# A change to a kernel

A Trainium2 kernel in raw Bass. Each change is traced through the code before it is run; then its result is given, and at the end why.

## The inputs

From the reference program:

~~~python
D_MODEL = 2048
BATCH = 1
SEQ = 256
DEPTH = 1
DEC_BATCH = 8
DEC_SEQ = 4
PAST_LEN = 1024
PAGE_SIZE = 128
ATTN_WIDTH = D_MODEL // 2
SSM_WIDTH = D_MODEL - ATTN_WIDTH
HEAD_DIM = 64
N_HEADS = ATTN_WIDTH // HEAD_DIM
N_KV_HEADS = 4
Q_PER_KV = N_HEADS // N_KV_HEADS
KV_WIDTH = N_KV_HEADS * HEAD_DIM
WINDOW = 128
BLOCK = 128
SSM_GROUP = 16
N_SSM_GROUPS = SSM_WIDTH // SSM_GROUP
STATE_DIM = 64
D_FF = 4 * D_MODEL
PROJ_WIDTH = ATTN_WIDTH + 2 * KV_WIDTH + SSM_WIDTH
EPS = 1e-6
NEG_INF = -1e30
DT_MIN = 1e-3
DT_MAX = 1e-1
kernel_name = 'hymba_swa_sink_s5_step'
_drawn_inputs = setup_inputs
def setup_inputs(seed: int = 0) -> dict:
    key = jax.random.key(seed)
    ks = jax.random.split(key, 32)
    f32 = jnp.float32
    nrm = lambda k, shape, s: jax.random.normal(k, shape, f32) * s
    gain = lambda k, shape: 1.0 + 0.05 * jax.random.normal(k, shape, f32)
    L = DEPTH
    G, P, H = N_SSM_GROUPS, STATE_DIM, SSM_GROUP
    a_im_base = math.pi * jnp.arange(P, dtype=f32)
    return {
        'x_prompt': nrm(ks[0], (BATCH, SEQ, D_MODEL), 1.0),
        'x_sample': nrm(ks[1], (DEC_BATCH, DEC_SEQ, D_MODEL), 1.0),
        'cache_k': nrm(ks[2], (L, DEC_BATCH, WINDOW, N_KV_HEADS, HEAD_DIM), 1.0),
        'cache_v': nrm(ks[3], (L, DEC_BATCH, WINDOW, N_KV_HEADS, HEAD_DIM), 1.0),
        'state_ssm_re': nrm(ks[4], (L, DEC_BATCH, G, P), 0.3),
        'state_ssm_im': nrm(ks[5], (L, DEC_BATCH, G, P), 0.3),
        'attn_norm_g': gain(ks[6], (L, D_MODEL)),
        'w_in': nrm(ks[7], (L, D_MODEL, PROJ_WIDTH), D_MODEL ** -0.5),
        'q_norm_g': gain(ks[8], (L, HEAD_DIM)),
        'k_norm_g': gain(ks[9], (L, HEAD_DIM)),
        'attn_sinks': nrm(ks[10], (L, N_HEADS), 1.0),
        'ssm_A_re': -0.5 + 0.01 * jax.random.normal(ks[11], (L, G, P), f32),
        'ssm_A_im': a_im_base + 0.01 * jax.random.normal(ks[12], (L, G, P), f32),
        'ssm_log_dt': jax.random.uniform(ks[13], (L, G), f32, math.log(DT_MIN), math.log(DT_MAX)),
        'ssm_B_re': nrm(ks[14], (L, G, P, H), (2 * H) ** -0.5),
        'ssm_B_im': nrm(ks[15], (L, G, P, H), (2 * H) ** -0.5),
        'ssm_C_re': nrm(ks[16], (L, G, H, P), (2 * P) ** -0.5),
        'ssm_C_im': nrm(ks[17], (L, G, H, P), (2 * P) ** -0.5),
        'ssm_D': nrm(ks[18], (L, SSM_WIDTH), 1.0),
        'w_glu': nrm(ks[19], (L, SSM_WIDTH, SSM_WIDTH), SSM_WIDTH ** -0.5),
        'b_glu': nrm(ks[20], (L, SSM_WIDTH), 0.01),
        'attn_out_g': gain(ks[21], (L, ATTN_WIDTH)),
        'ssm_out_g': gain(ks[22], (L, SSM_WIDTH)),
        'w_out': nrm(ks[23], (L, D_MODEL, D_MODEL), D_MODEL ** -0.5),
        'mlp_norm_g': gain(ks[24], (L, D_MODEL)),
        'w_mlp_up': nrm(ks[25], (L, D_MODEL, D_FF), D_MODEL ** -0.5),
        'w_mlp_down': nrm(ks[26], (L, D_FF, D_MODEL), D_FF ** -0.5),
    }
def setup_inputs(seed=0):
    import zlib
    import numpy as np
    out = dict(_drawn_inputs(seed))
    spreads = {}
    factors = {'q_norm_g': 2.949, 'ssm_A_re': 18.937, 'b_glu': 24.761}
    for name, (base, spread) in spreads.items():
        noise = np.random.default_rng([zlib.crc32(name.encode()), seed]).standard_normal(out[name].shape)
        drawn = base * np.exp(spread * noise) if base else spread * noise
        out[name] = __import__('jax').numpy.asarray(drawn.astype(out[name].dtype))
    for name, factor in factors.items():
        out[name] = (out[name] * factor).astype(out[name].dtype)
    return out
~~~

## The kernel

This version passes the check below. Parts that the changes do not touch are left out, as marked.

~~~python
from contextlib import ExitStack
import concourse.bass as bass
import numpy as np
from concourse import mybir
F32 = mybir.dt.float32
F32R = mybir.dt.float32r
ALU = mybir.AluOpType
ACT = mybir.ActivationFunctionType
AX = mybir.AxisListType
D_MODEL, SEQ, DEC_BATCH, DEC_SEQ = 2048, 256, 8, 4
ATTN_WIDTH = SSM_WIDTH = D_MODEL // 2
HEAD_DIM, N_KV_HEADS, Q_PER_KV, WINDOW = 64, 4, 4, 128
# ... lines 13 to 18 left out
P = 128
SAMPLE = DEC_BATCH * DEC_SEQ
TOK = SEQ + SAMPLE
KT = D_MODEL // P
QT = ATTN_WIDTH // P
PAIRS = N_GROUPS // 2
CHUNK = 16
NCHUNK = SEQ // CHUNK
MASKED = -1e30
STEP_K, STEP_N = 2, 512
STEP_COLS = STEP_K * STEP_N
OUTS = STEP_N // P
SLOTS = 4
GROUP_STEPS = KT // STEP_K
HALF_STEPS = GROUP_STEPS // 2
S_U0, S_KV, S_U1, S_Q0, S_Q1 = 0, 8, 16, 24, 32
S_WA = 40
S_GLU = S_WA + 4 * HALF_STEPS
S_WS = S_GLU + 2 * HALF_STEPS
S_MLP = S_WS + 4 * HALF_STEPS
# ... lines 39 to 52 stand in the diff
       ("up0", 1), ("up1", 1), ("rms_h", 1), ("up2", 1), ("up3", 1)]
)
UNIT = {name: i for i, (name, _) in enumerate(UNITS)}
N_UNITS = len(UNITS)
STEPS_AT_END = {"g_u0": S_KV, "g_kv": S_U1, "g_u1": S_Q0, "g_q0": S_Q1, "g_q1": S_WA}
for _g in range(4):
    STEPS_AT_END[f"wa{_g}"] = S_WA + HALF_STEPS * (_g + 1)
    STEPS_AT_END[f"ws{_g}"] = S_WS + HALF_STEPS * (_g + 1)
    STEPS_AT_END[f"up{_g}"] = S_MLP + GROUP_STEPS * (_g + 1)
    if _g < 2:
        STEPS_AT_END[f"glu{_g}"] = S_GLU + HALF_STEPS * (_g + 1)
def steps_at_end(unit):
    if unit < N_UNITS:
# ... lines 66 to 72 stand in the diff
SMALL = {}
def _small_columns():
    at = 0
    for name, width in (("g_in", KT), ("g_mlp", KT), ("g_attn", QT), ("g_ssm", QT), ("d_skip", QT),
                        ("b_glu", QT), ("g_q", 1), ("g_k", 1), ("sink_rows", 2),
                        ("sinks", N_HEADS), ("a_re", PAIRS), ("a_im", PAIRS), ("log_dt", PAIRS),
                        ("h0", 2 * PAIRS * DEC_BATCH), ("eps", 1)):
        SMALL[name] = slice(at, at + width)
        at += width
    return at
N_SMALL = _small_columns()
CONST = {"ident": slice(0, 128), "ones": slice(128, 256), "head_mean": slice(256, 384),
# ... lines 85 to 90 stand in the diff
    with ctx:
        place = [16512]
        def sb(name, cols, dt=F32, at=None):
            if at is None:
                at = place[0]
                place[0] += -(-4 * cols // 32) * 32
                assert place[0] <= 229344, place[0]
            return nc.alloc_sbuf_tensor_at(name, [P, cols], dt, offset=at), at
        def sem(name):
            return ctx.enter_context(nc.semaphore(name))
        T4 = OUTS * TOK
        w_raw, _ = sb("w_raw", SLOTS * STEP_COLS)
        w_hi, _ = sb("w_hi", SLOTS * STEP_COLS, F32R)
        w_lo, _ = sb("w_lo", SLOTS * STEP_COLS, F32R)
        h_t, _ = sb("h_t", KT * TOK)
        mov_a, at_a = sb("mov_a", KT * 2 * TOK, F32R)
        mov_b, at_b = sb("mov_b", KT * 2 * TOK, F32R)
        u_t, at_u = sb("u_t", QT * TOK)
        q_t, at_q = sb("q_t", QT * TOK)
# ... lines 110 to 127 stand in the diff
        b_bar, _ = sb("b_bar", 2 * 1024, at=at_c)
        states, _ = sb("states", 2 * 16 * TOK, at=at_b)
        v_cache, _ = sb("v_cache", DEC_BATCH * KV_WIDTH, at=at_bw)
        a_hi_end = at_a + 4 * QT * 2 * TOK
        k_cache, _ = sb("k_cache", 2 * DEC_BATCH * WINDOW, at=at_a)
        s_samp, _ = sb("s_samp", 4 * 160, at=at_a + 8192)
        pt_samp, _ = sb("pt_samp", 512, at=at_a + 8192 + 2560)
        pt_new, _ = sb("pt_new", 512, at=at_a + 8192 + 2560 + 2048)
        at_bias = at_a + 8192 + 2560 + 2048 + 2048
        sample_bias, _ = sb("sample_bias", 4 * SAMPLE_KEYS, at=at_bias)
        samp_o, _ = sb("samp_o", 2 * P, at=at_bias + 2560)
        q_blk, _ = sb("q_blk", 2 * DEC_BATCH * 32, at=a_hi_end + 6144 + 6144)
        disc, _ = sb("disc", 14 * PAIRS, at=at_sq)
        ssq_part, _ = sb("ssq_part", TOK, at=at_t1)
        last_1, _ = sb("last_1", 2 * 16 * 9, at=at_bw)
        s_head, _ = sb("s_head", 4 * 384, at=a_hi_end)
        pt_head, _ = sb("pt_head", 2 * 4 * 384, at=a_hi_end + 6144)
        t_b, _ = sb("t_b", 2 * T4, at=at_q)
        s_relu, _ = sb("s_relu", 2 * T4, at=at_u)
        psum = ctx.enter_context(nc.psum_tensor("psum", [P, 8, 512], F32))
# ... lines 148 to 153 left out
        a4 = mov_a[:, :].rearrange("p (k h t) -> p k h t", h=2, t=TOK)
# ... lines 155 to 157 left out
        u3 = u_t[:, :].rearrange("p (k t) -> p k t", t=TOK)
        q3 = q_t[:, :].rearrange("p (k t) -> p k t", t=TOK)
        kv3 = kv_t[:, :].rearrange("p (k t) -> p k t", t=TOK)
        v3 = v_tok[:, :].rearrange("p (k c) -> p k c", c=KV_WIDTH)
# ... lines 162 to 168 stand in the diff
        sq3 = sq[:, :].rearrange("p (k t) -> p k t", t=TOK)
        au3 = au[:, :].rearrange("p (k t) -> p k t", t=TOK)
        st4 = states[:, :].rearrange("p (r j t) -> p r j t", r=2, t=TOK)
        h0v = small[:, SMALL["h0"]].rearrange("p (r j n) -> p r j n", r=2, n=DEC_BATCH)
# ... lines 173 to 196 left out
        def banks(unit, n=OUTS, cols=TOK):
            b = 4 * (unit % 2)
            return psum[:, b:b + n, 0:cols]
        raw_loaded = [sem(f"raw_loaded{i}") for i in range(SLOTS)]
        x_loaded = [sem(f"x_loaded{i}") for i in range(4)]
        small_loaded = sem("small_loaded")
        const_loaded = sem("const_loaded")
# ... lines 204 to 210 left out
        lo_split = [sem(f"lo_split{i}") for i in range(SLOTS)]
        step_used = sem("step_used")
        psum_full = sem("psum_full")
        evacuated = [sem("evacuated_even"), sem("evacuated_odd")]
# ... lines 215 to 219 left out
        x_lo = sem("x_lo")
        x_squared = sem("x_squared")
        x_summed = sem("x_summed")
        rms_root = sem("rms_root")
        disc_arg = sem("disc_arg")
# ... lines 225 to 230 stand in the diff
        rsqrt_ready = sem("rsqrt_ready")
        k_ready = sem("k_ready")
        q_ready = sem("q_ready")
# ... lines 234 to 257 left out
        last_copied = sem("last_copied")
        q_blk_zero = sem("q_blk_zero")
        block = ctx.enter_context(nc.Block())
        def unit_free(pe, unit, past=0):
            if unit >= 2:
                pe.wait_ge(evacuated[unit % 2], past * 4 + evacuations(unit - 2))
        def unit_full(eng, unit, past=0):
            steps = steps_at_end(unit)
            if steps is None:
                eng.wait_ge(psum_full, small_units(unit))
            else:
                eng.wait_ge(step_used, past * BLOCK_STEPS + steps)
        def unit_read(eng, unit, past=0):
            eng.wait_ge(evacuated[unit % 2], past * 4 + evacuations(unit))
        @block.sync
        def _(sp):
            def load_step(n):
                if n >= SLOTS:
                    sp.wait_ge(lo_split[n % SLOTS], n // SLOTS)
                sp.dma_start(raw3[:, n % SLOTS, :], ins["w"][n, :, :]).then_inc(raw_loaded[n % SLOTS], 16)
            sp.dma_start(small[:, :], ins["small"][:, :]).then_inc(small_loaded, 16)
# ... lines 279 to 285 left out
            sp.dma_start(const[:, :], ins["const"][:, :]).then_inc(const_loaded, 16)
# ... lines 287 to 299 left out
            sp.wait_ge(k_ready, 1)
# ... lines 301 to 307 left out
            with sp.Fori(0, (N_STEPS - S_MLP) // SLOTS) as i:
                for s in range(SLOTS):
                    sp.wait_ge(lo_split[s], i + S_MLP // SLOTS)
# ... lines 311 to 313 left out
            for half, kept in enumerate((last_0, last_1)):
                sp.wait_ge(last_copied, half + 1)
# ... lines 316 to 322 left out
        def _(act):
            def hi_part(n, past=0):
                act.wait_ge(raw_loaded[n % SLOTS], past * (16 * BLOCK_STEPS // SLOTS) + (n // SLOTS + 1) * 16)
                if n >= SLOTS:
                    act.wait_ge(step_used, past * BLOCK_STEPS + n - SLOTS + 1)
                nc.scalar.activation(hi3[:, n % SLOTS, :], raw3[:, n % SLOTS, :], ACT.Copy) \
                    .then_inc(hi_split, 1)
            def hi_parts(steps, past=0):
                for n in steps:
                    hi_part(n, past)
            act.wait_ge(small_loaded, 16)
            nc.scalar.activation(disc3[:, DT, :], small[:, SMALL["log_dt"]], ACT.Exp).then_inc(disc_fun, 1)
            act.wait_ge(disc_arg, 1)
            nc.scalar.activation(disc3[:, MAG, :], disc3[:, AR, :], ACT.Exp).then_inc(disc_fun, 1)
            nc.scalar.activation(disc[:, SIN * PAIRS:(COS + 1) * PAIRS],
                                 disc[:, TH * PAIRS:(TC + 1) * PAIRS], ACT.Sin).then_inc(disc_fun, 1)
            for k in range(4):
                act.wait_ge(x_gained, k + 1)
                nc.scalar.activation(a4[:, 4 * k:4 * k + 4, 0, :], xg3[:, 4 * k:4 * k + 4, :], ACT.Copy) \
                    .then_inc(x_hi, 1)
                hi_part(k)
            nc.scalar.activation(x_sq[:, :], h_t[:, :], ACT.Square).then_inc(x_squared, 1)
            def root(unit, mean):
# ... lines 346 to 377 stand in the diff
            u = UNIT["kv_aux"]
            head_scale(u, sq3[:, 0:2, :], 2)
            b0 = 4 * (u % 2)
            nc.scalar.activation(v_tok[:, 0:512], psum[:, b0 + 2, 0:512], ACT.Copy).then_inc(evacuated[u % 2], 1)
            nc.scalar.activation(v_tok[0:SAMPLE, 512:768], psum[0:SAMPLE, b0 + 3, 0:256], ACT.Copy) \
# ... lines 383 to 400 stand in the diff
                    for b in range(4):
                        nc.scalar.activation(ss3[:, b, :], ss3[:, b, :], ACT.Exp, bias=stat[:, 36 + b:37 + b],
                                             accum_out=stat[:, 40 + b:41 + b])
                    nc.scalar.activation(stat[:, 44:48], stat[:, 44:48], ACT.Exp).then_inc(exp_ready, 1)
# ... lines 405 to 410 left out
                nc.scalar.activation(stat[:, 24:32], stat[:, 24:32], ACT.Exp).then_inc(exp_ready, 1)
            def pt_out(i):
# ... lines 413 to 416 left out
                nc.scalar.activation(pt4[:, i % 2, :, :], banks(u, 4, 384), ACT.Copy) \
                    .then_inc(evacuated[u % 2], 1)
            def mix_parts(m, dst):
                act.wait_ge(mix_raw, m + 1)
                if m:
                    act.wait_ge(mix_summed, m)
                nc.scalar.activation(sq3, au3, ACT.Square).then_inc(mix_squared, 1)
                act.wait_ge(mix_gained, m + 1)
# ... lines 425 to 431 stand in the diff
            unit_full(act, u)
            b0 = 4 * (u % 2)
            nc.scalar.activation(pt_samp[:, :], psum[:, b0, 0:512], ACT.Copy).then_inc(evacuated[u % 2], 1)
            nc.scalar.activation(pt_new[0:SAMPLE, :], psum[0:SAMPLE, b0 + 1, 0:512], ACT.Copy) \
                .then_inc(evacuated[u % 2], 1)
# ... lines 437 to 439 left out
            nc.scalar.activation(so3, psum[:, 4 * (u % 2):4 * (u % 2) + 2, 0:P], ACT.Copy) \
                .then_inc(evacuated[u % 2], 1)
# ... lines 442 to 451 left out
            nc.scalar.activation(u3[:, 0:4, :], u3[:, 0:4, :], ACT.Gelu_apprx_tanh).then_inc(gelu_ready, 1)
            hi_parts(range(56, 60))
            unit_read(act, UNIT["y1"])
            nc.scalar.activation(u3[:, 4:8, :], u3[:, 4:8, :], ACT.Gelu_apprx_tanh).then_inc(gelu_ready, 1)
# ... lines 456 to 459 left out
            for m in range(2):
# ... lines 461 to 469 left out
                gate.then_inc(evacuated[u % 2], 1)
# ... lines 471 to 473 left out
            def h_parts(g):
                act.wait_ge(added, 4 + g + 1)
                act.wait_ge(h_summed, g) if g else act.wait_ge(mix_summed, 4)
                nc.scalar.activation(sq3, h3[:, 4 * g:4 * g + 4, :], ACT.Square).then_inc(h_squared, 1)
                act.wait_ge(h_gained, g + 1)
                nc.scalar.activation(a4[:, 4 * g:4 * g + 4, 0, :], au3, ACT.Copy).then_inc(h_hi, 1)
# ... lines 480 to 486 left out
            def relu_part(g, past=0, before=0):
                act.wait_ge(hid_ready, past * 4 + (before + g + 1))
# ... lines 489 to 504 left out
        def _(dve):
            own = [0]
            def link(ins_):
                own[0] += 1
                ins_.then_inc(dve_done, 1)
# ... lines 510 to 518 left out
            def lo_parts(steps, past=0):
                for n in steps:
                    lo_part(n, past)
            def tt(out, x, y, op):
                return nc.vector.tensor_tensor(out, x, y, op)
# ... lines 524 to 573 left out
            def lo_x(k):
                dve.wait_ge(x_hi, k + 1)
                tt(a4[:, 4 * k:4 * k + 4, 1, :], xg3[:, 4 * k:4 * k + 4, :],
                   a4[:, 4 * k:4 * k + 4, 0, :].bitcast(F32), ALU.subtract).then_inc(x_lo, 1)
            gain_x(0)
            for k in range(4):
                if k < 3:
                    gain_x(k + 1)
                lo_x(k)
# ... lines 583 to 589 stand in the diff
                roots[0] += 1
                nc.vector.reciprocal(r_b[:, :], r_b[:, :]).then_inc(r_ready, 1)
                dve.wait_ge(r_ready, roots[0])
            def project_out(name, dst):
# ... lines 594 to 603 stand in the diff
                linked()
                link(tt(dst, dst, t1, ALU.add))
                linked()
                if final:
                    tt(dst, dst, t2[:, ::-1, :, :], ALU.add).then_inc(scanned, 1)
# ... lines 609 to 618 left out
            def scan_sample(half):
                re, im = by_pair(16 * half, DEC_BATCH)
                for i in range(DEC_SEQ):
                    src = h0v[:, :, 16 * half:16 * half + 16, :] if i == 0 else sample[:, :, :, :, i - 1]
                    multiply_add(sample[:, :, :, :, i], re, im, src, t1v[:, :, :, 0:DEC_BATCH],
                                 t2v[:, :, :, 0:DEC_BATCH])
            def scan_inside(half, steps):
                re, im = by_pair(16 * half, NCHUNK)
                for s in steps:
                    multiply_add(prompt[:, :, :, :, s], re, im, prompt[:, :, :, :, s - 1], t1v, t2v)
            def scan_across(half, chunks):
                js = slice(16 * half, 16 * half + 16)
                re = pw4[:, 0, js, :].unsqueeze(1).to_broadcast([P, 2, 16, CHUNK])
                im = pw4[:, 1:3, js, :]
# ... lines 633 to 656 stand in the diff
                                               stat[:, 48:49], buf, ALU.mult, ALU.mult).then_inc(q_ready, 1)
            dve.wait_ge(q_blk_zero, 1)
            dve.wait_ge(q_ready, 2)
            for half in range(2):
                rows = slice(64 * half, 64 * half + 64)
                for g in range(2):
                    src = q3[rows, 4 * g:4 * g + 4, SEQ:TOK].rearrange("p r (n i) -> p n r i", i=DEC_SEQ)
# ... lines 664 to 678 stand in the diff
                unit_full(dve, u)
                for b in range(4):
# ... lines 681 to 684 left out
                biased.then_inc(evacuated[u % 2], 1)
# ... lines 686 to 696 left out
                tt(stat[:, 24:32].rearrange("p (k b) -> p k b", k=2), sink,
                   stat[:, 8:16].rearrange("p (k b) -> p k b", k=2), ALU.add).then_inc(max_ready, 1)
# ... lines 699 to 710 left out
            def sample_max():
# ... lines 712 to 715 left out
                tt(ss3, banks(u, 4, SAMPLE_KEYS), bias, ALU.add).then_inc(evacuated[u % 2], 1)
# ... lines 717 to 725 left out
                tt(stat[:, 44:48].rearrange("p (g b) -> p g b", g=2), sink,
                   stat[:, 36:40].rearrange("p (g b) -> p g b", g=2), ALU.add).then_inc(max_ready, 1)
# ... lines 728 to 737 left out
            def mix_gain(m, name):
                dve.wait_ge(mix_squared, m + 1)
                tt(au3, au3, gain(name, slice(4 * (m % 2), 4 * (m % 2) + 4)), ALU.mult).then_inc(mix_gained, 1)
# ... lines 741 to 743 left out
                else:
                    link(nc.vector.tensor_reduce(ssq_part[:, :], sq3.rearrange("p k t -> p t k"), AX.X, ALU.add))
                    linked()
                    tt(ssq[:, :], ssq[:, :], ssq_part[:, :], ALU.add).then_inc(mix_summed, 1)
                    dve.wait_ge(mix_summed, m + 1)
            def mix_lo_part(m, dst, hi):
                dve.wait_ge(mix_hi, m + 1)
                dve.wait_ge(mix_gained, m + 1)
                tt(dst, au3, hi.bitcast(F32), ALU.subtract).then_inc(mix_lo, 1)
            def attention_out(g):
                u = UNIT[f"pv{g}"]
                if g:
                    dve.wait_ge(mix_lo, g)
                unit_full(dve, u)
                nc.vector.tensor_copy(au3[:, :, 0:SEQ], banks(u, 4, SEQ)).then_inc(evacuated[u % 2], 1)
                unit_read(dve, UNIT["spv"])
                nc.vector.tensor_copy(au3[:, :, SEQ:TOK].rearrange("p r (n i) -> p r n i", i=DEC_SEQ),
                                      so3[:, g, :].rearrange("p (n r i) -> p r n i", r=Q_PER_KV, i=DEC_SEQ)) \
# ... lines 762 to 790 stand in the diff
                if m >= 2:
                    dve.wait_ge(added, m - 1)
                tt(tb4[:, m % 2, :, :], banks(u), over_tiles(r_b[:, :], OUTS), ALU.mult) \
# ... lines 794 to 804 stand in the diff
            for m in range(2):
                dve.wait_ge(g_hi, m + 1)
                tt(a4[:, 8 + 4 * m:12 + 4 * m, 1, :], u3[:, 4 * m:4 * m + 4, :],
                   a4[:, 8 + 4 * m:12 + 4 * m, 0, :].bitcast(F32), ALU.subtract).then_inc(g_lo, 1)
            for m in range(2):
# ... lines 810 to 812 left out
                tt(au3, u3[:, 4 * m:4 * m + 4, :], tb4[:, m, :, :], ALU.mult).then_inc(mix_raw, 1)
# ... lines 814 to 817 left out
            def residual_out(g):
# ... lines 819 to 831 left out
                else:
                    link(nc.vector.tensor_reduce(ssq_part[:, :], sq3.rearrange("p k t -> p t k"), AX.X, ALU.add))
                    linked()
                    tt(ssq[:, :], ssq[:, :], ssq_part[:, :], ALU.add).then_inc(h_summed, 1)
# ... lines 836 to 845 left out
            def up_out(unit, g, past=0, split_before=0):
                unit_full(dve, unit, past)
                if g >= 2:
                    dve.wait_ge(hid_lo, past * 4 + (split_before + g - 1))
                nc.vector.tensor_scalar(sr4[:, g % 2, :, :], banks(unit), 0.0, None, ALU.max) \
                    .then_inc(evacuated[unit % 2], 1)
# ... lines 852 to 854 left out
            def down_out(g, past=0):
                unit = N_UNITS + g
                unit_full(dve, unit, past)
                dve.wait_ge(added, past * 4 + (8 + g - 1))
                tt(tb4[:, g % 2, :, :], banks(unit), over_tiles(r_b[:, :], OUTS), ALU.mult) \
                    .then_inc(evacuated[unit % 2], 1)
# ... lines 861 to 878 left out
        def _(pool):
            own = [0]
            def link(ins_):
                own[0] += 1
                ins_.then_inc(pool_done, 1)
            def linked():
                pool.wait_ge(pool_done, own[0])
            def tt(out, x, y, op):
                return nc.gpsimd.tensor_tensor(out, x, y, op)
# ... lines 888 to 896 left out
            tt(bbar4[:, 1, :, :], bbar4[:, 1, :, :], bnat4[:, 0, :, :], ALU.add).then_inc(bbar_ready, 1)
# ... lines 898 to 901 left out
            pool.wait_ge(x_lo, 4)
            n = 1
            while n < CHUNK:
# ... lines 905 to 917 left out
                if 2 * n == CHUNK:
                    minus_im.then_inc(powers_ready, 1)
# ... lines 920 to 923 left out
            def lo_parts(steps):
                for n in steps:
                    pool.wait_ge(hi_split, n + 1)
                    tt(lo3[:, n % SLOTS, :], raw3[:, n % SLOTS, :], hi3[:, n % SLOTS, :].bitcast(F32),
                       ALU.subtract).then_inc(lo_split[n % SLOTS], 1)
            def copy_last(half):
                pool.wait_ge(scanned, half + 1)
                if half:
                    unit_full(pool, UNIT["spv"])
                for r in range(2):
                    copied = nc.gpsimd.tensor_copy(last4[half][:, r, :, :], st4[:, r, :, SEQ - 1:TOK:DEC_SEQ])
                copied.then_inc(last_copied, 1)
            def add_group(g, unit, buf, past=0):
# ... lines 937 to 947 stand in the diff
                    lo_parts(range(n, n + 4))
                if g == 3:
                    copy_last(1)
# ... lines 951 to 953 left out
            def relu_lo(g, past=0, split_before=0):
                pool.wait_ge(hid_hi, past * 4 + (split_before + g + 1))
                tt(b4[:, 4 * g:4 * g + 4, 1, :], sr4[:, g % 2, :, :], b4[:, 4 * g:4 * g + 4, 0, :].bitcast(F32),
                   ALU.subtract).then_inc(hid_lo, 1)
# ... lines 958 to 965 left out
                add_group(g, N_UNITS + g, g % 2, N_BLOCKS - 1)
        @block.tensor
# ... lines 968 to 976 stand in the diff
                        k = STEP_K * i + kk
                        if ready:
                            ready(k)
                        for o in range(OUTS):
                            out = banks(unit)[:, o, :]
                            w_h = hi4[:, n % SLOTS, kk, o * P:(o + 1) * P]
                            w_l = lo4[:, n % SLOTS, kk, o * P:(o + 1) * P]
                            x_h, x_l = mov[:, tile0 + k, 0, :], mov[:, tile0 + k, 1, :]
                            mm(out, w_h, x_h, start=k == 0, stop=False)
                            mm(out, w_h, x_l, start=False, stop=False)
                            last_mm = mm(out, w_l, x_h, start=False, stop=k == n_steps * STEP_K - 1)
                    last_mm.then_inc(step_used, 1)
            def parts_ready(signal, before=0):
                def ready(k):
                    if k % 4 == 0:
                        pe.wait_ge(signal, before + k // 4 + 1)
                return ready
            def sum_over_features(unit, signal, count):
                unit_free(pe, unit)
# ... lines 996 to 1010 stand in the diff
                unit_free(pe, u)
                pe.wait_ge(scanned, half + 1)
                pe.wait_ge(c_ready, 1)
                for o in range(4):
                    for jj in range(4):
                        j = 16 * half + 4 * o + jj
                        out = psum[32 * jj:32 * jj + 32, 4 * (u % 2) + o, 0:TOK]
                        for r in range(2):
                            done = mm(out, c4[:, r, j, :], st4[:, r, j % 16, :], start=r == 0, stop=r == 1)
                done.then_inc(psum_full, 1)
            def head_means(name, squares, n):
                u = UNIT[name]
                unit_free(pe, u)
                for k in range(n):
                    done = mm(banks(u)[:, k, :], head_mean, squares[:, k, :])
                return done
            def scores(i):
                u = UNIT[f"sc{i}"]
                unit_free(pe, u)
                for b in range(4):
                    t, rows = 2 * i + b // 2, slice(64 * (b % 2), 64 * (b % 2) + 64)
                    out = banks(u, 4, 384)[:, b, :]
                    mm(out[:, 0:128], q3[rows, t, 0:128], kv3[rows, t // 4, 0:128])
                    done = mm(out[:, 128:384], q3[rows, t, 128:256], kv3[rows, t // 4, 0:256])
                done.then_inc(psum_full, 1)
            def turn_probs(i, n_softmax):
# ... lines 1037 to 1039 left out
                for b in range(4):
                    for k in range(3):
                        cols = slice(128 * k, 128 * k + 128)
                        done = nc.tensor.transpose(banks(u, 4, 384)[:, b, cols], sh3[:, b, cols], ident)
                done.then_inc(psum_full, 1)
            def attend(g):
# ... lines 1046 to 1049 left out
                for r in range(4):
                    for half in range(2):
                        rows = slice(64 * half, 64 * half + 64)
                        cols = slice(64 * (2 * g + half), 64 * (2 * g + half) + 64)
                        probs = pt4[:, r // 2, 2 * (r % 2) + half, :]
                        out = psum[rows, 4 * (u % 2) + r, 0:SEQ]
                        mm(out[:, 0:128], v3[:, 0, cols], probs[:, 0:128])
# ... lines 1057 to 1063 stand in the diff
            unit_free(pe, u)
            pe.wait_ge(bbar_ready, 1)
# ... lines 1066 to 1077 stand in the diff
            b0 = 4 * (UNIT["kv_aux"] % 2)
            for g in range(2):
                for t in range(2):
                    nc.tensor.transpose(psum[:, b0 + 2, t * KV_WIDTH + g * P:t * KV_WIDTH + (g + 1) * P],
                                        kv3[:, 2 + g, t * P:(t + 1) * P], ident)
                turned = nc.tensor.transpose(psum[0:SAMPLE, b0 + 3, g * P:(g + 1) * P],
# ... lines 1084 to 1095 stand in the diff
            u = UNIT["ssc"]
            unit_free(pe, u)
            pe.wait_ge(qblk_ready, 1)
            pe.wait_ge(kc_loaded, 16)
            for g in range(2):
                for n in range(DEC_BATCH):
                    out = psum[32 * (n % 4):32 * (n % 4) + 32, 4 * (u % 2) + 2 * g + n // 4, :]
# ... lines 1103 to 1109 stand in the diff
            u = UNIT["spt"]
            unit_free(pe, u)
            pe.wait_ge(probs_ready, 2)
            for b in range(4):
                nc.tensor.transpose(psum[:, 4 * (u % 2), b * P:(b + 1) * P], ss3[:, b, 0:WINDOW], ident)
                turned = nc.tensor.transpose(psum[0:SAMPLE, 4 * (u % 2) + 1, b * P:(b + 1) * P],
                                             ss3[:, b, WINDOW:WINDOW + SAMPLE], ident)
            turned.then_inc(psum_full, 1)
# ... lines 1118 to 1122 left out
            for g in range(2):
                for half in range(2):
# ... lines 1125 to 1127 left out
                    for n in range(DEC_BATCH):
                        done = mm(out[:, 16 * n:16 * n + 16], vc3[:, n, cols], pts[:, g, n, half, :],
                                  start=False, stop=n == DEC_BATCH - 1)
            done.then_inc(psum_full, 1)
# ... lines 1132 to 1148 left out
            for g in range(2):
                gemm(UNIT[f"up{g}"], S_MLP + GROUP_STEPS * g, GROUP_STEPS, a4, 0,
                     ready=parts_ready(h_lo) if g == 0 else None)
# ... lines 1152 to 1154 left out
            def block_groups(kind, b):
                first, unit, mov = (4, N_UNITS, b4) if kind == "down" else (8, N_UNITS + 4, a4)
                for g in range(4):
                    def ready(k, g=g):
# ... lines 1159 to 1174 left out
def _lay_out(x):
# ... lines 1176 to 1204 left out
    small = np.zeros((P, N_SMALL), f)
# ... lines 1206 to 1211 left out
    put("d_skip", _tiles(x["ssm_D"][0], QT))
# ... lines 1213 to 1247 left out
    before = np.where(j >= i, -(i + P - j), MASKED)
# ... lines 1249 to 1252 left out
    for n4, half, r, i, g, nb in np.ndindex(4, 2, Q_PER_KV, DEC_SEQ, 2, 2):
# ... lines 1254 to 1283 left out
~~~

## The check

Each version is built for the chip and then run in the instruction-level simulator with its race detector on. The run must end, and the outputs must be finite and agree with the reference within bounds. A version can fail by a data race, a semaphore race, a deadlock, NaN or inf, wrong values, a read of memory that it has not written, or a refusal by the build. The simulator fills memory that was never written with NaN and refuses most reads of bytes that still belong to an earlier tile.

## Change 1, to the kernel above

~~~diff
--- before.py
+++ after.py
@@ -39,14 +39,13 @@
 N_BLOCKS = 4
 BLOCK_STEPS = 8 * GROUP_STEPS
 N_STEPS = S_MLP + N_BLOCKS * BLOCK_STEPS
-POOL_SPLITS = range(S_U1, S_WA + 16)
+POOL_SPLITS = range(12, S_WA + 16)
 UNITS = (
-    [("g_u0", 1), ("rms_x", 1), ("b_turn", 1), ("g_kv", 1)]
+    [("g_u0", 1), ("rms_x", 1), ("none", 0), ("b_turn", 2)]
     + [(f"bu0_{k}", 1) for k in range(8)]
-    + [("g_u1", 1), ("kv_aux", 3), ("g_q0", 1), ("g_q1", 1), ("qn0", 1), ("qn1", 1), ("y0", 1),
-       ("sc0", 1), ("ssc", 1)]
+    + [("g_kv", 1), ("g_u1", 1), ("kv_aux", 3), ("g_q0", 1), ("y0", 1)]
     + [(f"bu1_{k}", 1) for k in range(8)]
-    + [("pt0", 1), ("sc1", 1), ("spt", 2), ("pt1", 1), ("spv", 1), ("pv0", 1), ("sc2", 1),
+    + [("g_q1", 1), ("qn0", 1), ("qn1", 1), ("sc0", 1), ("ssc", 1), ("pt0", 1), ("sc1", 1), ("spt", 2), ("pt1", 1), ("spv", 1), ("pv0", 1), ("sc2", 1),
        ("pt2", 1), ("sc3", 1), ("pt3", 1), ("pv1", 1),
        ("wa0", 1), ("rms_a", 1), ("wa1", 1), ("wa2", 1), ("wa3", 1), ("y1", 1),
        ("glu0", 1), ("glu1", 1), ("ws0", 1), ("rms_s", 1), ("ws1", 1), ("ws2", 1), ("ws3", 1),
@@ -66,7 +65,7 @@
         return STEPS_AT_END.get(UNITS[unit][0])
     return S_MLP + GROUP_STEPS * (4 + unit - N_UNITS + 1)
 def small_units(unit):
-    return sum(name not in STEPS_AT_END for name, _ in UNITS[:unit + 1])
+    return sum(name not in STEPS_AT_END and name != "none" for name, _ in UNITS[:unit + 1])
 def evacuations(unit):
     return sum(n for _, n in UNITS[unit % 2:unit + 1:2]) + len(
         range(N_UNITS + (unit - N_UNITS) % 2, unit + 1, 2))
@@ -85,6 +84,7 @@
          "delta": slice(384, 768)}
 N_CONST = 768
 SAMPLE_KEYS = WINDOW + SAMPLE
+SCAN_BEFORE_Q1 = 8
 SLOPES = [2.0 ** (-8.0 * (h + 1) / N_HEADS) for h in range(N_HEADS)]
 def build_program(nc, ins, outs):
     ctx = ExitStack()
@@ -110,18 +110,21 @@
         kv_t, _ = sb("kv_t", T4)
         v_tok, _ = sb("v_tok", 3 * KV_WIDTH)
         c_w, at_c = sb("c_w", 2 * PAIRS * 32)
-        b_w, at_bw = sb("b_w", 2 * QT * P)
+        b_hi, at_bw = sb("b_hi", 2 * QT * P, F32R)
         powers, _ = sb("powers", 3 * PAIRS * CHUNK)
         t_1, at_t1 = sb("t_1", 2 * 16 * CHUNK)
         t_2, _ = sb("t_2", 2 * 16 * CHUNK)
         sq, at_sq = sb("sq", T4)
-        au, _ = sb("au", T4)
+        au, at_au = sb("au", T4)
         small, _ = sb("small", N_SMALL)
         const, _ = sb("const", N_CONST)
         r_b, _ = sb("r_b", TOK)
         ssq, _ = sb("ssq", TOK)
         stat, _ = sb("stat", 49)
         last_0, _ = sb("last_0", 2 * 16 * 9)
+        b_lo = [sb(f"b_lo{k}", 2 * (QT // 2) * P, F32R, at=at_q + k * 4 * T4)[0] for k in range(2)]
+        u_hi, _ = sb("u_hi", T4, F32R, at=at_au)
+        u_lo, _ = sb("u_lo", T4, F32R, at=at_sq)
         x_g, _ = sb("x_g", KT * TOK, at=at_b)
         x_sq, _ = sb("x_sq", KT * TOK, at=at_b + 4 * KT * TOK)
         b_nat, _ = sb("b_nat", 2 * 1024, at=at_q)
@@ -162,7 +165,10 @@
         c4 = c_w[:, :].rearrange("p (r j c) -> p r j c", r=2, c=32)
         bbar4 = b_bar[:, :].rearrange("p (r j c) -> p r j c", r=2, c=32)
         bnat4 = b_nat[:, :].rearrange("p (r j c) -> p r j c", r=2, c=32)
-        bw4 = b_w[:, :].rearrange("p (r q m) -> p r q m", r=2, m=P)
+        bhi5 = b_hi[:, :].rearrange("p (h r q m) -> p h r q m", h=2, r=2, m=P)
+        blo4 = [t[:, :].rearrange("p (r q m) -> p r q m", r=2, m=P) for t in b_lo]
+        uhi3 = u_hi[:, :].rearrange("p (k t) -> p k t", t=TOK)
+        ulo3 = u_lo[:, :].rearrange("p (k t) -> p k t", t=TOK)
         pw4 = powers[:, :].rearrange("p (r j s) -> p r j s", r=3, s=CHUNK)
         t1v = t_1[:, :].rearrange("p (r j s) -> p r j s", r=2, s=CHUNK)
         t2v = t_2[:, :].rearrange("p (r j s) -> p r j s", r=2, s=CHUNK)
@@ -225,6 +231,8 @@
         disc_fun = sem("disc_fun")
         disc_ready = sem("disc_ready")
         bbar_ready = sem("bbar_ready")
+        u_hi_ready = sem("u_hi_ready")
+        u_lo_ready = sem("u_lo_ready")
         powers_ready = sem("powers_ready")
         c_ready = sem("c_ready")
         squared = sem("squared")
@@ -346,32 +354,36 @@
                 unit_full(act, unit)
                 nc.scalar.activation(r_b[:, :], banks(unit, 1)[:, 0, :], ACT.Sqrt, bias=eps, scale=mean) \
                     .then_inc(evacuated[unit % 2], 1)
-            hi_parts(range(4, 12))
-            act.wait_ge(const_loaded, 16)
+            hi_parts(range(4, 10))
             root(UNIT["rms_x"], 1.0 / D_MODEL)
             u = UNIT["b_turn"]
             unit_full(act, u)
-            nc.scalar.activation(b_w[:, :].rearrange("p (b n) -> p b n", b=4), banks(u, 4, 512), ACT.Copy) \
+            nc.scalar.activation(b_hi[:, :].rearrange("p (b n) -> p b n", b=4), banks(u, 4, 512), ACT.Copy) \
                 .then_inc(evacuated[u % 2], 1)
-            hi_parts(range(12, 20))
+            hi_parts(range(10, 12))
+            def u_hi_part(half):
+                unit_read(act, UNIT[f"g_u{half}"])
+                nc.scalar.activation(uhi3, u3[:, 4 * half:4 * half + 4, :], ACT.Copy).then_inc(u_hi_ready, 1)
             def bu_out(half):
                 if half:
                     unit_full(act, UNIT["y0"])
                     act.wait_ge(last_copied, 1)
-                for k in range(8):
+                for k in range(0, 8, 2):
                     u = UNIT[f"bu{half}_{k}"]
                     unit_full(act, u)
                     nc.scalar.activation(st4[:, :, 2 * k:2 * k + 2, :].rearrange("p r j t -> p j r t"),
                                          banks(u).rearrange("p (j r) t -> p j r t", r=2), ACT.Copy) \
                         .then_inc(evacuated[u % 2], 1)
+            u_hi_part(0)
+            act.wait_ge(powers_ready, 1)
+            act.wait_ge(x_summed, 1)
+            bu_out(0)
+            hi_parts(range(12, 20))
             unit_read(act, UNIT["g_kv"])
-            act.wait_ge(bbar_ready, 1)
-            act.wait_ge(powers_ready, 1)
             nc.scalar.activation(sq3[:, 0:2, :], kv3[:, 0:2, :], ACT.Square).then_inc(squared, 1)
-            bu_out(0)
+            hi_parts(range(20, 28))
             act.wait_ge(c_loaded, 16)
             nc.scalar.mul(c4[:, 1, :, :], c4[:, 1, :, :], -1.0).then_inc(c_ready, 1)
-            hi_parts(range(20, 28))
             def head_scale(unit, dst, n):
                 unit_full(act, unit)
                 nc.scalar.activation(dst, banks(unit, n), ACT.Ln, bias=eps).then_inc(evacuated[unit % 2], 1)
@@ -383,18 +395,22 @@
                 .then_inc(evacuated[u % 2], 1)
             unit_read(act, u)
             nc.scalar.activation(sq3[:, 0:2, :], sq3[:, 0:2, :], ACT.Exp, scale=-0.5).then_inc(rsqrt_ready, 1)
+            u_hi_part(1)
             hi_parts(range(28, 36))
+            bu_out(1)
             unit_read(act, UNIT["g_q0"])
-            act.wait_ge(k_ready, 1)
+            unit_full(act, UNIT["bu1_7"])
             nc.scalar.activation(sq3, q3[:, 0:4, :], ACT.Square).then_inc(squared, 1)
-            hi_parts(range(36, 44))
+            hi_parts(range(36, 40))
+            head_scale(UNIT["qn0"], sq3, 4)
+            unit_read(act, UNIT["qn0"])
+            nc.scalar.activation(sq3, sq3, ACT.Exp, scale=-0.5).then_inc(rsqrt_ready, 1)
+            hi_parts(range(40, 44))
             unit_read(act, UNIT["g_q1"])
             nc.scalar.activation(au3, q3[:, 4:8, :], ACT.Square).then_inc(squared, 1)
-            for u, buf in ((UNIT["qn0"], sq3), (UNIT["qn1"], au3)):
-                head_scale(u, buf, 4)
-            for u, buf in ((UNIT["qn0"], sq3), (UNIT["qn1"], au3)):
-                unit_read(act, u)
-                nc.scalar.activation(buf, buf, ACT.Exp, scale=-0.5).then_inc(rsqrt_ready, 1)
+            head_scale(UNIT["qn1"], au3, 4)
+            unit_read(act, UNIT["qn1"])
+            nc.scalar.activation(au3, au3, ACT.Exp, scale=-0.5).then_inc(rsqrt_ready, 1)
             def exps(i):
                 act.wait_ge(max_ready, i + 1)
                 if i == 1:
@@ -425,7 +441,6 @@
                 nc.scalar.activation(dst, au3, ACT.Copy).then_inc(mix_hi, 1)
             exps(0)
             exps(1)
-            bu_out(1)
             pt_out(0)
             exps(2)
             u = UNIT["spt"]
@@ -583,7 +598,7 @@
                 lo_part(k)
             dve.wait_ge(x_squared, 1)
             nc.vector.tensor_reduce(ssq[:, :], xsq3.rearrange("p k t -> p t k"), AX.X, ALU.add).then_inc(x_summed, 1)
-            lo_parts(range(4, 12))
+            lo_parts(range(4, 10))
             roots = [0]
             def one_over_root(unit):
                 unit_read(dve, unit)
@@ -594,10 +609,33 @@
                 u = UNIT[name]
                 unit_full(dve, u)
                 tt(dst, banks(u), over_tiles(r_b[:, :], OUTS), ALU.mult).then_inc(evacuated[u % 2], 1)
+            def u_lo_part(half):
+                dve.wait_ge(u_hi_ready, half + 1)
+                if half:
+                    dve.wait_ge(k_ready, 1)
+                tt(ulo3, u3[:, 4 * half:4 * half + 4, :], uhi3.bitcast(F32), ALU.subtract).then_inc(u_lo_ready, 1)
+            def bu_out(half):
+                if half:
+                    dve.wait_ge(last_copied, 1)
+                for k in range(1, 8, 2):
+                    u = UNIT[f"bu{half}_{k}"]
+                    unit_full(dve, u)
+                    nc.vector.tensor_copy(st4[:, :, 2 * k:2 * k + 2, :].rearrange("p r j t -> p j r t"),
+                                          banks(u).rearrange("p (j r) t -> p j r t", r=2)) \
+                        .then_inc(evacuated[u % 2], 1)
             one_over_root(UNIT["rms_x"])
+            u = UNIT["b_turn"]
+            dve.wait_ge(evacuated[u % 2], evacuations(u) - 1)
+            for half in range(2):
+                turned = tt(b_lo[half][:, :].rearrange("p (r n) -> p r n", r=2), banks(u, 4, 512)[:, 2 * half:2 * half + 2, :],
+                            b_hi[:, 1024 * half:1024 * half + 1024].rearrange("p (r n) -> p r n", r=2).bitcast(F32),
+                            ALU.subtract)
+            turned.then_inc(evacuated[u % 2], 1)
+            lo_parts(range(10, 12))
             project_out("g_u0", u3[:, 0:4, :])
-            lo_parts(range(12, 20))
-            project_out("g_kv", kv3)
+            dve.wait_ge(powers_ready, 1)
+            u_lo_part(0)
+            bu_out(0)
             def multiply_add(dst, re, im, src, t1, t2, final=False):
                 link(tt(t1, re, src, ALU.mult))
                 link(tt(t2, im, src, ALU.mult))
@@ -633,24 +671,38 @@
                 for c in chunks:
                     carry = prompt[:, :, :, c - 1, CHUNK - 1].unsqueeze(3).to_broadcast([P, 2, 16, CHUNK])
                     multiply_add(prompt[:, :, :, c, :], re, im, carry, t1v, t2v, final=c == NCHUNK - 1)
+            def y_out(half):
+                u = UNIT[f"y{half}"]
+                unit_full(dve, u)
+                for o in range(4):
+                    q = 4 * half + o
+                    at = SMALL["d_skip"].start + q
+                    done = nc.vector.scalar_tensor_tensor(u3[:, q, :], u3[:, q, :], small[:, at:at + 1],
+                                                          banks(u)[:, o, :], ALU.mult, ALU.add)
+                done.then_inc(evacuated[u % 2], 1)
             def states_there(half):
                 unit_read(dve, UNIT[f"bu{half}_6"])
                 unit_read(dve, UNIT[f"bu{half}_7"])
-            dve.wait_ge(powers_ready, 1)
             states_there(0)
             scan_sample(0)
-            scan_inside(0, range(1, 5))
+            scan_inside(0, range(1, 8))
+            project_out("g_kv", kv3)
+            scan_inside(0, range(8, 16))
             project_out("g_u1", u3[:, 4:8, :])
-            scan_inside(0, range(5, 9))
+            scan_across(0, range(1, 4))
             dve.wait_ge(rsqrt_ready, 1)
             nc.vector.scalar_tensor_tensor(kv3[:, 0:2, :], kv3[:, 0:2, :], small[:, SMALL["g_k"]],
                                            sq3[:, 0:2, :], ALU.mult, ALU.mult).then_inc(k_ready, 1)
-            scan_inside(0, range(9, 16))
+            u_lo_part(1)
+            link(nc.vector.tensor_scalar(stat[:, 48:49], small[:, SMALL["g_q"]], HEAD_DIM ** -0.5, None, ALU.mult))
+            scan_across(0, range(4, 16))
             project_out("g_q0", q3[:, 0:4, :])
-            scan_across(0, range(1, 9))
+            y_out(0)
+            bu_out(1)
+            states_there(1)
+            scan_sample(1)
+            scan_inside(1, range(1, SCAN_BEFORE_Q1))
             project_out("g_q1", q3[:, 4:8, :])
-            link(nc.vector.tensor_scalar(stat[:, 48:49], small[:, SMALL["g_q"]], HEAD_DIM ** -0.5, None, ALU.mult))
-            scan_across(0, range(9, 16))
             for m, buf in ((0, sq3), (1, au3)):
                 dve.wait_ge(rsqrt_ready, 2 + m)
                 nc.vector.scalar_tensor_tensor(q3[:, 4 * m:4 * m + 4, :], q3[:, 4 * m:4 * m + 4, :],
@@ -664,15 +716,6 @@
                     dst = qb4[rows, g, :, 16 * half:16 * half + 16].rearrange("p n (r i) -> p n r i", i=DEC_SEQ)
                     copied = nc.vector.tensor_copy(dst, src)
             copied.then_inc(qblk_ready, 1)
-            def y_out(half):
-                u = UNIT[f"y{half}"]
-                unit_full(dve, u)
-                for o in range(4):
-                    q = 4 * half + o
-                    at = SMALL["d_skip"].start + q
-                    done = nc.vector.scalar_tensor_tensor(u3[:, q, :], u3[:, q, :], small[:, at:at + 1],
-                                                          banks(u)[:, o, :], ALU.mult, ALU.add)
-                done.then_inc(evacuated[u % 2], 1)
             delta = const[:, CONST["delta"]]
             def soft_max(i):
                 u = UNIT[f"sc{i}"]
@@ -762,29 +805,34 @@
                     .then_inc(mix_raw, 1)
                 mix_gain(g, "g_attn")
                 mix_lo_part(g, a4[:, 4 * g:4 * g + 4, 1, :], a4[:, 4 * g:4 * g + 4, 0, :])
-            y_out(0)
+            done = [SCAN_BEFORE_Q1 - 1]
+            def scan_more(n):
+                for k in range(done[0], done[0] + n):
+                    if k < CHUNK - 1:
+                        scan_inside(1, [k + 1])
+                    elif k < 2 * (CHUNK - 1):
+                        scan_across(1, [k - CHUNK + 2])
+                done[0] += n
             soft_max(0)
             sample_max()
             soft_scale(0, 1)
             sample_scale()
-            states_there(1)
-            scan_sample(1)
-            scan_inside(1, range(1, 3))
+            scan_more(1)
             soft_max(1)
-            scan_inside(1, range(3, 5))
+            scan_more(2)
             soft_scale(1, 3)
-            scan_inside(1, range(5, 7))
+            scan_more(3)
             soft_max(2)
-            scan_inside(1, range(7, 9))
+            scan_more(1)
+            attention_out(0)
             soft_scale(2, 4)
-            attention_out(0)
-            scan_inside(1, range(9, 11))
+            scan_more(2)
             soft_max(3)
-            scan_inside(1, range(11, 13))
+            scan_more(2)
             soft_scale(3, 5)
-            scan_inside(1, range(13, 16))
+            scan_more(3)
             attention_out(1)
-            scan_across(1, range(1, 5))
+            scan_more(1)
             def scale_out(name, m):
                 u = UNIT[name]
                 unit_full(dve, u)
@@ -794,11 +842,10 @@
                     .then_inc(evacuated[u % 2], 1)
             one_over_root(UNIT["rms_a"])
             scale_out("wa0", 0)
-            scan_across(1, range(5, 8))
+            scan_more(5)
             scale_out("wa1", 1)
-            scan_across(1, range(8, 11))
+            scan_more(30)
             scale_out("wa2", 2)
-            scan_across(1, range(11, 16))
             scale_out("wa3", 3)
             lo_parts(range(56, 60))
             y_out(1)
@@ -937,11 +984,12 @@
                 unit_read(pool, unit, past)
                 tt(h3[:, 4 * g:4 * g + 4, :], h3[:, 4 * g:4 * g + 4, :], tb4[:, buf, :, :], ALU.add) \
                     .then_inc(added, 1)
-            lo_parts(range(POOL_SPLITS.start, S_WA))
+            lo_parts(range(POOL_SPLITS.start, S_Q1 + SLOTS))
+            copy_last(0)
+            lo_parts(range(S_Q1 + SLOTS, S_WA))
             unit_full(pool, UNIT["g_q1"])
             nc.gpsimd.memset(q_blk[:, :], 0.0).then_inc(q_blk_zero, 1)
             lo_parts(range(S_WA, S_WA + SLOTS))
-            copy_last(0)
             for g in range(4):
                 n = S_WA + SLOTS + 4 * g
                 if g < 3:
@@ -968,9 +1016,11 @@
         def _(pe):
             def mm(out, lhs_t, rhs, start=True, stop=True):
                 return nc.tensor.matmul(out, lhs_t, rhs, start=start, stop=stop)
-            def gemm(unit, first_step, n_steps, mov, tile0, past=0, past_units=0, ready=None):
-                unit_free(pe, unit, past_units)
-                for i in range(n_steps):
+            def gemm(unit, first_step, n_steps, mov, tile0, past=0, past_units=0, ready=None, part=None):
+                part = part or range(n_steps)
+                if part.start == 0:
+                    unit_free(pe, unit, past_units)
+                for i in part:
                     n = first_step + i
                     pe.wait_ge(lo_split[n % SLOTS], past * (BLOCK_STEPS // SLOTS) + (n // SLOTS + 1))
                     for kk in range(STEP_K):
@@ -996,15 +1046,22 @@
                 pe.wait_ge(signal, count)
                 mm(banks(unit, 1)[:, 0, :], ones, ssq[:, :]).then_inc(psum_full, 1)
             def project_pairs(half):
-                unit_read(pe, UNIT[f"g_u{half}"])
+                unit_read(pe, UNIT["b_turn"])
+                pe.wait_ge(u_hi_ready, half + 1)
+                pe.wait_ge(u_lo_ready, half + 1)
                 for k in range(8):
                     u = UNIT[f"bu{half}_{k}"]
                     unit_free(pe, u)
                     for jj in range(2):
                         j = 16 * half + 2 * k + jj
                         rows = slice(32 * (j % 4), 32 * (j % 4) + 32)
+                        q = j // 4 % 4
                         for r in range(2):
-                            done = mm(banks(u)[:, 2 * jj + r, :], bw4[rows, r, j // 4, :], u3[rows, j // 4, :])
+                            out = banks(u)[:, 2 * jj + r, :]
+                            b_h, b_l = bhi5[rows, half, r, q, :], blo4[half][rows, r, q, :]
+                            mm(out, b_h, uhi3[rows, q, :], stop=False)
+                            mm(out, b_h, ulo3[rows, q, :], start=False, stop=False)
+                            done = mm(out, b_l, uhi3[rows, q, :], start=False)
                     done.then_inc(psum_full, 1)
             def project_states(half):
                 u = UNIT[f"y{half}"]
@@ -1057,7 +1114,7 @@
                         mm(out[:, 128:256], v3[:, 0, cols], probs[:, 128:256], stop=False)
                         done = mm(out[:, 128:256], v3[:, 1, cols], probs[:, 256:384], start=False)
                 done.then_inc(psum_full, 1)
-            gemm(UNIT["g_u0"], S_U0, GROUP_STEPS, a4, 0, ready=parts_ready(x_lo))
+            gemm(UNIT["g_u0"], S_U0, GROUP_STEPS, a4, 0, ready=parts_ready(x_lo), part=range(6))
             pe.wait_ge(const_loaded, 16)
             sum_over_features(UNIT["rms_x"], x_summed, 1)
             u = UNIT["b_turn"]
@@ -1066,12 +1123,12 @@
             for r in range(2):
                 for q in range(QT):
                     turned = nc.tensor.transpose(
-                        banks(u, 4, 512)[:, 2 * r + q // 4, (q % 4) * P:(q % 4 + 1) * P],
+                        banks(u, 4, 512)[:, 2 * (q // 4) + r, (q % 4) * P:(q % 4 + 1) * P],
                         bbar4[:, r, 4 * q:4 * q + 4, :].rearrange("p j c -> p (j c)"), ident)
             turned.then_inc(psum_full, 1)
+            gemm(UNIT["g_u0"], S_U0, GROUP_STEPS, a4, 0, part=range(6, GROUP_STEPS))
+            project_pairs(0)
             gemm(UNIT["g_kv"], S_KV, GROUP_STEPS, a4, 0)
-            unit_read(pe, UNIT["b_turn"])
-            project_pairs(0)
             gemm(UNIT["g_u1"], S_U1, GROUP_STEPS, a4, 0)
             pe.wait_ge(squared, 1)
             head_means("kv_aux", sq3, 2)
@@ -1084,12 +1141,14 @@
                                              kv3[:, 2 + g, SEQ:TOK], ident)
             turned.then_inc(psum_full, 1)
             gemm(UNIT["g_q0"], S_Q0, GROUP_STEPS, a4, 0)
-            gemm(UNIT["g_q1"], S_Q1, GROUP_STEPS, a4, 0)
+            project_states(0)
+            project_pairs(1)
+            gemm(UNIT["g_q1"], S_Q1, GROUP_STEPS, a4, 0, part=range(4))
             pe.wait_ge(squared, 2)
             head_means("qn0", sq3, 4).then_inc(psum_full, 1)
+            gemm(UNIT["g_q1"], S_Q1, GROUP_STEPS, a4, 0, part=range(4, GROUP_STEPS))
             pe.wait_ge(squared, 3)
             head_means("qn1", au3, 4).then_inc(psum_full, 1)
-            project_states(0)
             pe.wait_ge(k_ready, 1)
             pe.wait_ge(q_ready, 1)
             scores(0)
@@ -1103,7 +1162,6 @@
                     mm(out[:, 0:WINDOW], qb4[:, g, n, :], kc4[:, g, n, :])
                     done = mm(out[:, WINDOW:WINDOW + SAMPLE], qb4[:, g, n, :], kv3[:, g, SEQ:TOK])
             done.then_inc(psum_full, 1)
-            project_pairs(1)
             turn_probs(0, 1)
             pe.wait_ge(q_ready, 2)
             scores(1)
~~~

### Trace

**1. Hunks in order.**
- `POOL_SPLITS` starts at 12. `UNITS` is reordered with a placeholder `("none", 0)`, and `b_turn` has 2 evacuations.
- `small_units` skips `none`. `SCAN_BEFORE_Q1 = 8` is added.
- `b_w` becomes `b_hi` (F32R). `b_lo` lies over `q_t`, `u_hi` over `au` and `u_lo` over `sq`.
- New views `bhi5`, `blo4`, `uhi3`, `ulo3`; new semaphores `u_hi_ready`, `u_lo_ready`.
- ACT: hi parts regrouped; even `bu` units only; `qn0` and `qn1` separated; the `const_loaded` wait dropped.
- DVE: `b_lo`, `u_lo_part`, odd `bu` units; scans and `y_out(0)` moved; `scan_more`; `attention_out(0)` before `soft_scale(2, 4)`.
- Pool: `copy_last(0)` between steps 35 and 36.
- PE: `gemm` takes `part`; three F32R products for each `r` of a pair; `b_turn` bank order; units reordered.

**2. Unit numbers and banks.** g_u0=0, rms_x=1, none=2, b_turn=3, bu0=4..11, g_kv=12, g_u1=13, kv_aux=14, g_q0=15, y0=16, bu1=17..24, g_q1=25, qn0=26, qn1=27, sc0=28, ssc=29, pt0=30.
- g_u0 stays open in banks 0-3 while rms_x and b_turn use banks 4-7. g_q1 stays open in 4-7 while qn0 uses 0-3. Neither open group loses its written-bits to another group's start.
- bu0_0 waits for even ≥ 1+0 = 1; bu0_1 waits for odd ≥ 1+2 = 3. These match the real increments.
- `psum_full`: rms_x 1, b_turn 2, bu0 3..10, kv_aux 11, y0 12, bu1 13..20, qn0 21, qn1 22, sc0 23, ssc 24. PE issues them in that order.

**3. Can different increments meet an evacuation wait?** For b_turn, ACT raises odd to 2. DVE waits for `evacuations(u) - 1` = 2, then raises it to 3. In bu0 the even units are ACT's and the odd ones DVE's; in bu1 the reverse. Each parity has one incrementing engine there, and neighbouring units are ordered by PE's `unit_free`. The two engines do not read one b_turn bank together either. Closed.

**4. The split g_u0 gemm.** `part=range(6)` covers k=0..11, so `ready` waits only for x_lo 1, 2 and 3. The second part reads k=12..15 with no `ready`. Is x_lo 4 lost? Between the parts stands `sum_over_features(UNIT["rms_x"], x_summed, 1)`. DVE increments `x_summed` on an instruction after `lo_x(3)`, and the Trainium skill's PSUM page calls the VectorE queue strict FIFO, with updates fired at completion. `lo_x(3)` itself waited for x_hi 4, so both halves are covered. A later part keeps `start=k == 0` false and so accumulates.

**5. Weight steps.** ACT takes 0-3, 4-9, 10-11, 12-19, 20-27, 28-35, 36-39, 40-43: no gap. DVE splits 0-11, Pool 12 onward.
- hi 9 needs step_used 6, which the first part gives. hi 10 needs 7, from step 6, whose lo part is in DVE's `range(4, 10)`.
- hi 35 needs 32, the end of g_q0. hi 39 needs 36, which g_q1's first four steps give before PE waits for `squared` 2; ACT squares before hi 36. hi 43 needs 40, from steps 36-39, which PE issues after qn0.
- Pool's `copy_last(0)` waits for `scanned` 1. Lo parts through 35 are done by then; g_q0 needs only 31 and the scan needs no later step. No cycle.

**6. B layout and F32R operands.** Bank `2 * (q // 4) + r`, column block q%4, flattens to `(h r q m)`, as `bhi5` reads. `b_lo[half]` takes banks 2·half and 2·half+1. For j=0 q=0; for j=17 q=4%4=0, with `uhi3` then holding u tiles 4-7; for j=31 q=3. ACT and DVE write F32R tiles, as the existing splits do. The products are hi·hi, hi·lo, lo·hi, started once. Each output bank gets one row tile within a unit; the next use follows evacuation.

**7. Aliases.**
- `b_lo0` takes 4096 bytes at at_q, `b_lo1` 4096 at at_q+4608, ending at 8704 of 9216. `b_nat` is last read by the printed Pool add incrementing `bbar_ready`, and b_turn waits on that. g_q0 and g_q1 overwrite `b_lo` only after PE's pairs for that half, since their `unit_full` follows those matmuls.
- `u_lo` covers `disc`; DVE waits for `powers_ready` first. `states` is 36864 bytes, exactly x_g plus x_sq; ACT waits for `powers_ready` and `x_summed`.
- For half 1, ACT reaches `u_hi_part(1)` after kv_aux, behind all bu0 matmuls. DVE waits for `k_ready` before replacing `sq`. ACT waits for bu1_7 before squaring into `sq`, and au follows that.
- Whether Pool's hidden temporaries use `au` or `q_t` is not printed.

**8. States, half 1.** ACT waits for y0 full and `last_copied` 1; DVE's `y_out(0)` waits for y0, and its `bu_out(1)` for the copy. `y_out(0)` overwrites u3[0:4] only after u_hi and u_lo of half 0. `c_ready` is set after hi 27, which needs g_u1 complete, and does not depend on y0. `states_there(1)` waits for both evacuators.

**9. `scan_more`.** Steps 1..7 are done, and the counter is 7. It becomes 8, 10, 13, 14, 16, 18, 21, 22, 27; `scan_more(30)` handles 27..29 and ignores the rest. k=7 gives inside step 8, k=14 step 15, k=15 across chunk 1, k=29 chunk 15, which increments `scanned`. No step is skipped or repeated. Pool's `copy_last(1)` comes at g=3, after its steps through 55, so it does not starve wa1.

**10. Key and query chain.** `rsqrt_ready` counts kv_aux, qn0, qn1, as DVE waits 1, 2, 3. `stat[:, 48:49]` is written with `link`, and the scans' `linked()` precedes its use. `q_blk_zero` needs g_q1 only.

**11. `attention_out(0)` before `soft_scale(2, 4)`.** sc2 follows pv0 in PE order, so pv0 is full once `soft_max(2)` has passed. DVE then waits for ACT's `mix_parts(0)`. If ACT had `pt_out(2)` before that, it would wait for probabilities that `soft_scale(2, 4)` makes, and the two would stop. The lines that fix ACT's order are left out. exps(3) before `mix_parts(0)` is harmless, since `max_ready` 4 is already raised. No printed line shows a cycle.

**12. Later units.** wa0 moves from unit 40 to 41, changing all later parities. `banks`, `evacuated` and `evacuations` all take the unit number, the block ones included, so banks and counts move together.

**13. Weighing.** No printed fault remains. The riskiest new access is g_u0's second part reading tiles 12-15 without `ready`, closed by the `x_summed` wait between the parts. The moved `attention_out(0)` leaves a residual deadlock risk, and hidden Pool temporaries a smaller race risk. The forecast is a pass.

Verdict before the run: it passes the check (chance of passing: 77 in 100).

### Result

The version passed the check.

## Why change 1 passed

A near version failed with a data race:

~~~text
RaceCondition: Single-core race (core 0)
WRITE(u_lo_75) without proper synchronization with prior op READ(sq_64) which is DVE instruction #144, but this WRITE is only synchronized with DVE instructions through #143.
[cut]
~~~

From that version to this one:

~~~diff
--- before.py
+++ after.py
@@ -612,4 +612,6 @@
             def u_lo_part(half):
                 dve.wait_ge(u_hi_ready, half + 1)
+                if half:
+                    dve.wait_ge(k_ready, 1)
                 tt(ulo3, u3[:, 4 * half:4 * half + 4, :], uhi3.bitcast(F32), ALU.subtract).then_inc(u_lo_ready, 1)
             def bu_out(half):
@@ -1122,5 +1124,5 @@
                 for q in range(QT):
                     turned = nc.tensor.transpose(
-                        banks(u, 4, 512)[:, 2 * r + q // 4, (q % 4) * P:(q % 4 + 1) * P],
+                        banks(u, 4, 512)[:, 2 * (q // 4) + r, (q % 4) * P:(q % 4 + 1) * P],
                         bbar4[:, r, 4 * q:4 * q + 4, :].rearrange("p j c -> p (j c)"), ident)
             turned.then_inc(psum_full, 1)
~~~

The tightest new reuse is `u_lo`, declared `at=at_sq`, over bytes DVE itself reads just before. For half 1 DVE issues the `scalar_tensor_tensor` on `kv3[:, 0:2, :]` that reads `sq3[:, 0:2, :]`, then `u_lo_part(1)` writes `ulo3`. `u_hi_ready` comes from ACT after `unit_read` of g_u1, so it says nothing about that read. The line `dve.wait_ge(k_ready, 1)` closes it, because the reading instruction itself carries `.then_inc(k_ready, 1)`.

The near version lacks that wait. Its message gives WRITE(u_lo_75) against READ(sq_64), DVE instruction #144, with order known only through #143; #144 is likely the key scaling. The deciding rule comes from the message: queue order alone does not order two overlapping DVE accesses for the checker. The Trainium skill reports a stale same-engine read-after-write.

The other differing line puts a transpose in bank `2 * (q // 4) + r`, as `bhi5` reads with `(h r q m)` and as the `b_lo` halves take banks `2 * half:2 * half + 2`. With `2 * r + q // 4`, banks 1 and 2 trade contents; wrong values would be likely.

On a chip. No chip run of this version is shown, and a pass in the simulator leaves that open.

The trace in hindsight. The forecast was right. Step 7 decided it with "DVE waits for `k_ready` before replacing `sq`", the very wait the near version lacked; step 6 closed the bank order by matching it to `(h r q m)`. In step 5 the phrase "Pool 12 onward" is too wide: `POOL_SPLITS` ends at step 55, and DVE still runs `lo_parts(range(56, 60))`; the forecast did not rest on it. Step 11 rested on left-out ACT order and step 7 left Pool's hidden temporaries open; the pass settles both for the simulator only. Step 13 named the `x_lo` read as riskiest, although the near run broke at `u_lo`.

To carry over. When a new buffer is laid over one that the same engine has just read, check that a wait or an explicit drain before the overwriting instruction covers that last read, for example a wait on a semaphore raised by that reader, and not only its input's producer. When a transposed layout is regrouped, check the bank formula against the view that reads it.
